# A change to a kernel

A Trainium2 kernel in Tile. Each change is traced through the code before it is run; then its result is given, and at the end why.

## The inputs

From the reference program:

~~~python
D_MODEL = 1024
BATCH = 1
SEQ = 256
DEPTH = 1
CHUNK = 64
CONV_A_GROUPS = 8
CONV_A_GROUP_DIM = D_MODEL // 16
CONV_A_DIM = CONV_A_GROUPS * CONV_A_GROUP_DIM
CONV_A_WIDTH = 3
DN_HEADS = 4
DN_HEAD_DIM = D_MODEL // 8
DN_DIM = DN_HEADS * DN_HEAD_DIM
DN_CONV_WIDTH = 4
MIX_DIM = CONV_A_DIM + DN_DIM
IN_PROJ_DIM = 3 * CONV_A_DIM + 4 * DN_DIM + 2 * DN_HEADS
N_GROUPS = 4
EXPERTS_PER_GROUP = 8
N_EXPERTS = N_GROUPS * EXPERTS_PER_GROUP
TOP_K = 2
EXPERT_FF = D_MODEL // 2
MOE_BLOCK = 128
EPS = 1e-6
DEPTH_2 = 2
N_EVEN = (DEPTH_2 + 1) // 2
N_ODD = DEPTH_2 // 2
RET_HEADS = 4
RET_DV = D_MODEL // 2 // RET_HEADS
RET_DK = RET_DV
ROPE_BASE = 10000.0
GLA_HEADS = 4
GLA_DV = D_MODEL // 2 // GLA_HEADS
GLA_DK = GLA_DV // 2
GLA_RANK = 16
GLA_TAU = 16.0
AB_IN = sum(AB_SIZES)
HGRN_DK = 128
HGRN_HEADS = D_MODEL // HGRN_DK
HGRN_DV = D_MODEL // HGRN_HEADS
C_IN = 4 * D_MODEL
D_FF = ((8 * D_MODEL // 3 + 255) // 256) * 256
N_EXPERTS_2 = 8
_drawn_inputs = setup_inputs
def setup_inputs(seed=0):
    out = dict(first_inputs(seed))
    for name, value in second_inputs(seed + 1).items():
        if name != "x":
            out[name + "_2"] = value
    return out
def setup_inputs(seed=0):
    import zlib
    import numpy as np
    out = dict(_drawn_inputs(seed))
    spreads = {}
    factors = {'norm_mix_g_2': 2.91,
     'norm_ffn_g_2': 9.13,
     'final_norm_g_2': 8.076,
     'gla_b_a2_2': 4.074,
     'ret_norm_g_2': 22.853,
     'gla_norm_g_2': 8.0,
     'hgrn_lb_logits_2': 8.0,
     'hgrn_norm_g_2': 30.417}
    for name, (base, spread) in spreads.items():
        noise = np.random.default_rng([zlib.crc32(name.encode()), seed]).standard_normal(out[name].shape)
        drawn = base * np.exp(spread * noise) if base else spread * noise
        out[name] = __import__('jax').numpy.asarray(drawn.astype(out[name].dtype))
    for name, factor in factors.items():
        out[name] = (out[name] * factor).astype(out[name].dtype)
    return out
~~~

## The kernel

This version passes the check below. Parts that the changes do not touch are left out, as marked.

~~~python
import math
from contextlib import ExitStack
import numpy as np
import concourse.bass as bass
import concourse.tile as tile
from concourse import mybir
from concourse.bass import ds
from concourse._compat import with_exitstack
F32 = mybir.dt.float32
F32R = mybir.dt.float32r
I32 = mybir.dt.int32
AF = mybir.ActivationFunctionType
ALU = mybir.AluOpType
AX = mybir.AxisListType
D = 1024
T = 256
KD = 8
# ... lines 18 to 24 left out
    ca.append(np.broadcast_to(np.arange(1, 129, dtype=f), (128, 128)))
# ... lines 26 to 34 left out
        same = (row // (2 * s)) == (col // (2 * s))
# ... lines 36 to 40 left out
        same = (row // s) == (col // s)
# ... lines 42 to 50 left out
        same = (j64 // (2 * s)) == (c64 // (2 * s))
# ... lines 52 to 102 left out
def kernel_body(ctx: ExitStack, tc: tile.TileContext, I, out: bass.AP, dbg=None, stop=None):
    nc = tc.nc
    dbg = dbg or {}
    PE, V, S, G = nc.tensor, nc.vector, nc.scalar, nc.gpsimd
    base = ctx.enter_context(tc.tile_pool(name="base", bufs=1))
    wraw = ctx.enter_context(tc.tile_pool(name="wraw", bufs=6))
    wsp = ctx.enter_context(tc.tile_pool(name="wsp", bufs=4))
    PSP, env = {}, {}
    PA = ctx.enter_context(tc.tile_pool(name="psa", bufs=2, space=bass.MemoryType.PSUM))
    PB = ctx.enter_context(tc.tile_pool(name="psb", bufs=2, space=bass.MemoryType.PSUM))
    PC = ctx.enter_context(tc.tile_pool(name="psc", bufs=4, space=bass.MemoryType.PSUM))
    def banks(**kinds):
        for kind, pools in kinds.items():
# ... lines 116 to 127 left out
    X = base.tile([128, 2, D], F32, name="X")
    xs = I["x"][0].rearrange("(t p) d -> p t d", p=128)
    CA = base.tile([128, 4 * 128 + 33], F32, name="CA")
# ... lines 131 to 134 left out
    ident = CA[:, 0:128]
# ... lines 136 to 138 left out
    iota = CA[:, 384:512]
# ... lines 140 to 145 left out
    def col(nm, i=0):
        o = _COL[nm] + i
        return COLS[:, o:o + 1]
    def col8(nm, i):
        return COLS[:, _COL[nm] + i:_COL[nm] + i + 8]
    small = ctx.enter_context(tc.tile_pool(name="small", bufs=2))
    b8 = ctx.enter_context(tc.tile_pool(name="b8", bufs=4))
    gbp = ctx.enter_context(tc.tile_pool(name="gbp", bufs=1))
    rtp = ctx.enter_context(tc.tile_pool(name="rtp", bufs=1))
    def big(dt=F32, name="b8"):
        return b8.tile([128, 2048], dt, name=name, tag="b8")
    def load_gain(src):
        gb = gbp.tile([128, D], F32, name="gb", tag="gb")
# ... lines 159 to 161 left out
        V.tensor_scalar(dst, ss, scale, EPS, op0=ALU.mult, op1=ALU.add)
# ... lines 163 to 169 left out
        return S.activation(junk, src, AF.Square, accum_out=ss[:, t, n:n + 1])
# ... lines 171 to 180 left out
        for _ in range(n):
            tc.keep_in_program_order(PE.matmul(ps[:, 0:128], src, src, start=True, stop=True, skip_group_check=True))
    class Norm:
        def __init__(self, gain, pools, prior=None):
            self.gb = load_gain(gain)
            self.rot = [pools, 0]
            self.prior = None
            if prior is not None:
                both = big()
                self.prior, self.Z = both[:, 0:D], both[:, D:]
                nc.gpsimd.dma_start(self.prior, bcast_rows(prior, D))
                G.tensor_tensor(self.gb, self.gb, self.prior, op=ALU.mult)
        def begin(self, at_once=False):
# ... lines 194 to 204 left out
            self.rs = small.tile([128, 2], F32, name="rs")
# ... lines 206 to 209 left out
        def stage(self, t, n):
            ns = slice(n * 512, n * 512 + 512)
            H, ss, junk = self.H, self.ss, self.junk
            c = slice(t, t + 1)
            rs = self.rs[:, c]
# ... lines 215 to 240 left out
            dg = base.tile([128, 128], F32, name=f"dg{t}")
# ... lines 242 to 249 left out
        def turn(self, t, dg, behind):
            for q in range(2):
# ... lines 252 to 259 left out
                self.done = split(self.xh[o], self.xl[o], ps.rearrange("p (c t) -> p c t", c=4), behind=behind)[0]
        def scale_prior(self):
            for t in range(2):
                queue_behind(rms_cols(self.rs1, self.ss1, t), self.rooted)
                G.tensor_tensor(X[:, t], X[:, t], self.prior, op=ALU.mult)
                G.tensor_scalar(X[:, t], X[:, t], self.rs1[:, t:t + 1], None, op0=ALU.mult)
# ... lines 266 to 273 stand in the diff
            G.tensor_tensor(self.rw, self.rw, gcol[:, :, None].to_broadcast([128, KD, n]), op=ALU.mult)
# ... lines 275 to 292 stand in the diff
                PE.transpose(ps[:, c * 128:c * 128 + 128], X[:, t, k * 128:(k + 1) * 128], ident)
            V.tensor_copy(HT[:, 4 * h:4 * h + 4, t * 128:t * 128 + 128], ps.rearrange("p (c t) -> p c t", c=4))
            if h == 0:
                rms_first(rs, self.ss, t)
                return
            self.rooted = None
            rms_cols(rs, self.ss, t)
            ps = bank("nt", self.rot)
            for k in range(KD):
# ... lines 302 to 320 stand in the diff
            assert shape == tuple(src.shape)
            return views
        return start_raw(src)
    def load_ahead(*srcs, after=None):
        for src in srcs:
            ring["ahead"].append((tuple(src.shape), start_raw(src, after)))
    def start_raw(src, after=None):
        if len(src.shape) == 4:
            srcs = [src[:, i] for i in range(src.shape[1])]
        else:
            rows = min(2048 // src.shape[2], src.shape[1])
# ... lines 332 to 342 stand in the diff
                tc.add_manual_dep(i.ins, after.ins.name, mybir.DependencyInfo(
                    mybir.DependencyClass.Sync, mybir.DependencyReason.DATA))
            views.append(v)
        return views
    def split_w(views, after=None):
# ... lines 348 to 352 left out
        for v in views:
            for i in range(0, v.shape[1], h):
# ... lines 355 to 357 left out
                _, lo_i = split(hi, lo, v[:, i:i + n, :], eng if after is not None or len(parts) < 3 else V, ring["behind"] if eng is G and len(parts) >= ring["free"] else None)
# ... lines 359 to 371 left out
    def proj_fm(w, c0, n, xh, xl, sink, parts=None):
# ... lines 373 to 401 left out
    def out_acc(acc, w, r0, nk, yh, yl, k0, first, last, nxt=None):
        raw = load_raw(w[r0:r0 + 128 * nk, :].rearrange("(k p) c -> p k c", p=128))
# ... lines 404 to 427 left out
        V.tensor_tensor(xs_, xs_, acc[t][n], op=ALU.add)
# ... lines 429 to 431 left out
        ps = bank()
        for f, sq in enumerate(tiles):
            PE.matmul(ps[0:n, 0:256], sel(f, n), sq, start=(f == 0), stop=(f == len(tiles) - 1))
        row = env["wk"].tile([8, 256], F32, name="ssrow", tag="NW")
        V.tensor_copy(row[0:n], ps[0:n, 0:256])
        pt = bank()
# ... lines 438 to 444 left out
    def mixer1(norm, nxt):
        es = ExitStack()
        banks(ps=[PA, PB], pj=[PC], acc=[PC])
        wk = es.enter_context(tc.tile_pool(name="p1", bufs=1))
        wk2 = es.enter_context(tc.tile_pool(name="p1b", bufs=2))
        env["sm"] = es.enter_context(tc.tile_pool(name="p1s", bufs=2))
# ... lines 451 to 463 left out
        G.tensor_tensor(SL, ones, U, op=ALU.subtract)
# ... lines 465 to 470 left out
        ps = bank()
# ... lines 472 to 477 left out
        ps = bank()
# ... lines 479 to 487 left out
        V.tensor_scalar(beta, beta, 1.0, None, op0=ALU.add)
# ... lines 489 to 494 left out
        V.scalar_tensor_tensor(a, a, 0.0, l1, op0=ALU.max, op1=ALU.add)
# ... lines 496 to 531 left out
            sq = wk2.tile([128, 4, 256], F32, name="tmp")
# ... lines 533 to 545 left out
        V.tensor_tensor(bk2, bk2, beta, op=ALU.mult)
# ... lines 547 to 626 left out
            sq = wk2.tile([128, 4, 256], F32, name="tmp")
# ... lines 628 to 649 left out
        V.tensor_tensor(so, pso, rq2, op=ALU.mult)
        V.tensor_scalar(so, so, 1.0 / 128, EPS, op0=ALU.mult, op1=ALU.add)
        V.reciprocal(so, so)
        V.tensor_tensor(so, so, rq2, op=ALU.mult)
# ... lines 654 to 666 left out
        ab = wk2.tile([128, 4, 256], F32, name="tmp")
# ... lines 668 to 681 left out
        V.tensor_tensor(ya, ya, ab, op=ALU.mult)
# ... lines 683 to 709 left out
        S.activation(e, e, AF.Exp, scale=-1.0)
        V.tensor_scalar(u, e, 1.0, None, op0=ALU.add)
        V.tensor_scalar(d, u, -1.0, None, op0=ALU.add)
        S.activation(u, u, AF.Ln)
        V.tensor_scalar(z, d, 0.0, None, op0=ALU.is_equal)
        V.tensor_scalar(d, d, 1e-30, None, op0=ALU.max)
        V.reciprocal(d, d)
        V.tensor_tensor(u, u, d, op=ALU.mult)
        V.tensor_tensor(u, u, z, op=ALU.add)
        V.tensor_tensor(u, u, e, op=ALU.mult)
        return u
    iom = base.tile([128, 32], F32, name="iom")
    def first_max(src, nm):
# ... lines 723 to 725 left out
        def last(v):
            return (v[:, :, None] if len(shape) == 3 else v[:, :, :, None]).to_broadcast(shape)
        mx = env["sm"].tile(shape[:-1], F32, name=nm + "_mx")
        V.reduce_max(mx, src, axis=AX.X)
        eq = env["sm"].tile(shape, F32, name=nm + "_eq")
        V.tensor_tensor(eq, src, last(mx), op=ALU.is_equal)
        V.tensor_tensor(eq, eq, io, op=ALU.mult)
        mn = env["sm"].tile(shape[:-1], F32, name=nm + "_mn")
        V.tensor_reduce(mn, eq, axis=AX.X, op=ALU.min)
        oh = env["sm"].tile(shape, F32, name=nm + "_oh")
        V.tensor_tensor(oh, io, last(mn), op=ALU.is_equal)
# ... lines 737 to 739 left out
    def strict_ones(wk, tag="SUr"):
# ... lines 741 to 744 left out
    def positions_in_expert(SUr, C, n, pos1):
        ps = bank()
# ... lines 747 to 752 left out
        V.scalar_tensor_tensor(pos1, ps[:, 0:2 * n].rearrange("p (t e) -> p t e", t=2), 1.0, C.bitcast(F32),
                               op0=ALU.add, op1=ALU.mult)
        return pc[:, 0:n]
    def largest_count(cnt):
        cm = env["sm"].tile([128, 1], F32, name="cm")
        V.reduce_max(cm, cnt, axis=AX.X)
# ... lines 759 to 773 stand in the diff
        V.tensor_scalar(Wo, pos1, float(cap), None, op0=ALU.is_gt)
        V.tensor_tensor(Wo, Wo, Wt, op=ALU.mult)
        cnt = sm.tile([128, 1], F32, name="cnt")
        V.memset(cnt, 1.0)
        with tc.For_i(0, n_e, 1) as e:
            oh = sm.tile([128, n_e], F32, name="oh_o")
# ... lines 780 to 784 left out
            V.tensor_scalar(cnt, cnt, 1.0, None, op0=ALU.add)
            def piece(src, i):
                G.dma_start(W[i % 2][:, None, :], src)
                return W[i % 2]
            for c in range(ff // 512):
                for t in range(2):
# ... lines 791 to 797 stand in the diff
                    hs = tmp(F32, "hs_o")
                    S.activation(hs, pg, AF.Silu)
                    V.tensor_tensor(hs, hs, pu, op=ALU.mult)
                    pt = bank()
                    for k in range(4):
                        PE.transpose(pt[:, k * 128:(k + 1) * 128], hs[:, k::4], ident)
# ... lines 804 to 814 left out
    def moe1(route, nxt):
        NE, CAP = 32, 32
        NQ = NE // 4
        es = ExitStack()
        banks(nt=[PA, PB], gu=[PA], py=[PB], ps=[PC])
        wk = es.enter_context(tc.tile_pool(name="m1", bufs=1))
        wk2 = es.enter_context(tc.tile_pool(name="m1b", bufs=2))
# ... lines 822 to 829 stand in the diff
            return w[e].rearrange("(p k) f -> p k f", k=KD)[:, 4 * h:4 * h + 4, :]
        def d_piece(e, h, by_rows):
            v = wd[e].rearrange("(p k) c -> p k c", k=4)
# ... lines 833 to 841 stand in the diff
        el = LG[:, :, 4:36].rearrange("p t (g e) -> p t g e", g=4)
        sm = env["sm"]
        m1, oh1 = first_max(el, "t1")
# ... lines 845 to 848 left out
        ohg8 = ohg[:, :, :, None].to_broadcast([128, 2, 4, 8])
        C = wk.tile([128, 2, NE], F32R, name="C")
        Wt = wk.tile([128, 2, NE], F32, name="Wt")
        V.tensor_tensor(rest, oh1, oh2, op=ALU.add)
# ... lines 853 to 867 stand in the diff
            S.activation(ge, ge, AF.Exp)
            gp = sm.tile([128, 2], F32, name="gp")
            tc.keep_in_program_order(V.reduce_sum(gp, ge, axis=AX.X))
# ... lines 871 to 886 left out
            for v, oh in ((s8, oh1), (m2, oh2)):
                tc.keep_in_program_order(V.tensor_tensor(v, v, den, op=ALU.mult))
                tc.keep_in_program_order(V.tensor_tensor(oh, oh, v[:, :, :, None].to_broadcast(g4), op=ALU.mult))
            tc.keep_in_program_order(V.tensor_tensor(Wt.rearrange("p t (g e) -> p t g e", g=4), oh1, oh2, op=ALU.add))
# ... lines 891 to 902 stand in the diff
                    raw = [load_raw(gu_piece(w, 4 * q + 2 * b + e, h))[0] for e in range(2)]
                    for k in range(4):
                        if before is not None and b == 0 and k % 2 == 0:
# ... lines 906 to 936 stand in the diff
            gt = wk.tile([128, 256], F32, name="gt_s")
# ... lines 938 to 943 stand in the diff
                        for e in range(2):
                            j = 2 * b + e
                            w = raw[e][:, kk, 512 * n:512 * n + 512] if len(ns) == 2 else raw[e][:, kk]
# ... lines 947 to 953 stand in the diff
                    PE.matmul(po, gt[:, t * 128:(t + 1) * 128], ys, start=True, stop=True)
                    xs_ = X[:, t, n * 512:(n + 1) * 512]
                    V.tensor_tensor(xs_, xs_, po, op=ALU.add)
                    if nx is not None:
# ... lines 958 to 970 left out
        places(0)
        weights()
# ... lines 973 to 984 stand in the diff
            hd = stage_h(hs)
            if q + 1 == NQ:
                nx = nxt and nxt()
                if nx is not None:
                    nx.begin()
                stage_down(q, hd, nx)
            else:
                if q % 2 == 0 and q + 2 < NQ:
# ... lines 993 to 998 stand in the diff
        ring["i"] = 0
        es.close()
    CAT_S = [64, 32, 16, 8, 4, 2, 1]
    class Hier:
        def __init__(self, wk, wk2):
            self.wk, self.wk2 = wk, wk2
            self.M = wk.tile([128, 12 * 128], F32R, name="Mh")
            nc.gpsimd.dma_start(self.M, I["c_m"])
            self.n = 0
            self.STs = [wk.tile([128, 384], F32, name=f"ST{i}") for i in range(2)]
            for z in self.STs:
                G.memset(z[64:128, 0:64], 0.0)
                G.memset(z[64:128, 256:320], 0.0)
            self.dm = wk.tile([128, 7, 64], F32, name="dm")
            nc.gpsimd.dma_start(self.dm, I["c_p2"][:, 0:448].rearrange("p (l c) -> p l c", l=7))
# ... lines 1014 to 1032 left out
        def scores(self, A, kq, p0, pn):
            ps = slice(p0, p0 + pn)
            ST = self.STs[self.n % 2]
# ... lines 1036 to 1042 left out
            dg = ST.rearrange("p (b c) -> p b c", b=3)
            S.copy(dg[0:64, 0:3:2, 64:128], far[0:64, 128:256].rearrange("p (b c) -> p b c", b=2))
            near = self.wk.tile([128, 2, 64], F32, name="NS")
# ... lines 1046 to 1077 left out
    def mixer2(norm, nxt):
        es = ExitStack()
        banks(dec=[PA], sc=[PB], ps=[PB], pj=[PC], acc=[PC])
        wk = es.enter_context(tc.tile_pool(name="p2", bufs=1))
        wk2 = es.enter_context(tc.tile_pool(name="p2b", bufs=2))
        env["sm"] = es.enter_context(tc.tile_pool(name="p2s", bufs=2))
# ... lines 1084 to 1086 left out
        first = split_w(load_raw(cols_of(w, 2048, 512)))
# ... lines 1088 to 1112 left out
        ps = bank()
# ... lines 1114 to 1118 left out
        ps = bank()
# ... lines 1120 to 1126 left out
        V.scalar_tensor_tensor(zg, zg, 0.0, l1, op0=ALU.min, op1=ALU.subtract)
# ... lines 1128 to 1139 left out
        V.tensor_scalar(ang, ang, invf, None, op0=ALU.mult)
        MAGIC = 12582912.0
        V.tensor_scalar(rn, ang, 1.0 / (2 * math.pi), None, op0=ALU.mult)
        V.tensor_scalar(rn, rn, MAGIC, None, op0=ALU.add)
# ... lines 1144 to 1155 left out
        V.tensor_scalar(SIN, SIN, sgn, None, op0=ALU.mult)
# ... lines 1157 to 1187 left out
        for h in range(4):
            f, p0 = h // 2, (h % 2) * 64
            ST = hier.scores(A[f], KQ[f], p0, 64)
# ... lines 1191 to 1217 left out
        wk2 = es.enter_context(tc.tile_pool(name="ff", bufs=2))
        xh, xl = norm.result()
        wg, wu, wd = I["ffn_w_gate_2"][0], I["ffn_w_up_2"][0], I["ffn_w_down_2"][0]
        ff = wg.shape[1]
# ... lines 1222 to 1243 left out
        for i, (c0, nf) in enumerate(blocks):
# ... lines 1245 to 1250 left out
    def mixer3(norm, nxt):
        es = ExitStack()
        banks(dec=[PA], sc=[PB], ps=[PB], pj=[PC], acc=[PC])
        wk = es.enter_context(tc.tile_pool(name="p3", bufs=1))
        wk2 = es.enter_context(tc.tile_pool(name="p3b", bufs=2))
        env["sm"] = es.enter_context(tc.tile_pool(name="p3s", bufs=2))
# ... lines 1257 to 1263 left out
        V.tensor_tensor(mx, L0, L1, op=ALU.max)
# ... lines 1265 to 1286 left out
        gcol = col("hgrn_norm_g_2")
# ... lines 1288 to 1326 left out
        def heads(g):
            SQ = gbp.tile([128, 4, 256], F32, name="SQ3", tag="gb")
            for i in range(4):
# ... lines 1330 to 1332 left out
                ST = hier.scores(A, KQ[h], 0, 128)
# ... lines 1334 to 1345 left out
        s0 = head_scales(heads(0))
# ... lines 1347 to 1356 left out
    def moe2(route, nxt):
        NE, CAP = 8, 96
        NS = CAP // 32
        es = ExitStack()
        banks(gu=[PC, PC, PA], ps=[PB])
        wk = es.enter_context(tc.tile_pool(name="m2", bufs=1))
        wk2 = es.enter_context(tc.tile_pool(name="m2b", bufs=2))
        wk3 = es.enter_context(tc.tile_pool(name="m2h", bufs=NS))
        env["sm"] = es.enter_context(tc.tile_pool(name="m2s", bufs=1))
# ... lines 1366 to 1379 stand in the diff
            v = wd[e, 2048:3584, :].rearrange("(c p r) d -> p c r d", c=4, r=3)
            return v[:, i - 8, 0:2] if i < 12 else v[:, 2 * (i - 12):2 * (i - 12) + 2, 2]
        def blocks(i):
            if i < 8:
# ... lines 1384 to 1393 stand in the diff
        neg = env["sm"].tile([128, 2, NE], F32, name="neg")
        V.scalar_tensor_tensor(neg, oh1, -3e38, LG, op0=ALU.mult, op1=ALU.add)
        m2_, oh2 = first_max(neg, "t2")
        C = wk.tile([128, 2, NE], F32R, name="C2")
        V.tensor_tensor(C, oh1, oh2, op=ALU.add)
# ... lines 1399 to 1406 stand in the diff
            tc.keep_in_program_order(V.tensor_scalar(m1, m2_, 1.0, None, op0=ALU.add))
            tc.keep_in_program_order(V.reciprocal(m1, m1))
            tc.keep_in_program_order(V.tensor_tensor(m2_, m2_, m1, op=ALU.mult))
            tc.keep_in_program_order(V.tensor_tensor(oh1, oh1, bc(m1, NE), op=ALU.mult))
            tc.keep_in_program_order(V.tensor_tensor(oh2, oh2, bc(m2_, NE), op=ALU.mult))
# ... lines 1412 to 1443 stand in the diff
            for t in range(2):
                PE.matmul(pt[:CAP, 256:257], P[:, t], Wt[:, t, e:e + 1], start=(t == 0), stop=(t == 1),
                          skip_group_check=True)
            gt = wk2.tile([128, 256], F32R, name="gt2")
            S.copy(gt[:CAP], pt[:CAP, :256])
# ... lines 1449 to 1483 stand in the diff
            pu = product(e, f, wu)
            for s in range(NS):
                V.tensor_tensor(hs[s][:, :W], hs[s][:, :W], pu[s][:, :W], op=ALU.mult)
            HT = wk.tile([128, 4, J, CAP], F32, name=f"hT{f}")
            def turn(s):
                pt = bank()
                for j in range(J):
                    v = hs[s][:, 256 * (j // 2) + j % 2:256 * (j // 2) + 256:2] if f == 0 else hs[s][:, j:W:3]
                    PE.transpose(pt[:, j * 128:(j + 1) * 128], v, ident)
                for c in range(4):
                    (S.copy if (s + c) % 2 else V.tensor_copy)(
                        HT[:, c, :, 32 * s:32 * s + 32],
                        pt[:, :J * 128].rearrange("p (j c s) -> p c j s", c=4, s=32)[:, c])
            for s in range(NS):
                todo.append(lambda s=s: turn(s))
            return HT.rearrange("p c j s -> p (c j) s")
        def down(e, HT):
            py = [bank("gu") for _ in range(NS)]
            raws = {}
            def mult(i, groups):
                for s in groups:
                    for n in range(2):
                        for r, (f, b) in enumerate(blocks(i)):
                            g = 32 * (2 * n + r)
                            PE.matmul(py[s][g:g + 32, :], HT[f][:, b, 32 * s:32 * s + 32],
                                      raws[i][:, r, n * 512:(n + 1) * 512], start=(i == 0), stop=(i == 13),
                                      skip_group_check=True)
# ... lines 1511 to 1528 left out
            def scatter(n, t):
                po = bank()
                PE.matmul(po, gt[:CAP, t * 128:(t + 1) * 128], yh[:CAP, n], start=True, stop=False)
                PE.matmul(po, gt[:CAP, t * 128:(t + 1) * 128], yl[:CAP, n], start=False, stop=True)
                xs_ = X[:, t, n * 512:(n + 1) * 512]
                V.tensor_tensor(xs_, xs_, po, op=ALU.add)
            for n in range(2):
# ... lines 1536 to 1566 stand in the diff
        xes.close()
        ring["pools"] = [wraw] * 6
        ring["i"] = 0
        es.close()
    def final_norm(g):
        gb = load_gain(g)
        H = big().rearrange("p (t d) -> p t d", t=2)
        Y = big().rearrange("p (t d) -> p t d", t=2)
        ss = small.tile([128, 2, 2], F32, name="ss")
        rs = small.tile([128, 2], F32, name="rs")
        ov = out[0].rearrange("(t p) d -> p t d", p=128)
        for n in range(2):
            ns = slice(n * 512, n * 512 + 512)
# ... lines 1580 to 1584 left out
        for t in range(2):
            rms_cols(rs, ss, t)
            for n in range(2):
                ns = slice(n * 512, n * 512 + 512)
# ... lines 1589 to 1591 left out
                else:
                    S.activation(Y[:, t, ns], Y[:, t, ns], AF.Copy, scale=rs[:, t:t + 1])
                (nc.scalar if n else nc.sync).dma_start(ov[:, t, ns], Y[:, t, ns])
    def done():
# ... lines 1596 to 1610 stand in the diff
    for i, (nm, phase, make) in enumerate(phases):
        if only is not None and nm != only:
            continue
        if cur is None:
# ... lines 1615 to 1619 left out
        made = []
# ... lines 1621 to 1624 left out
        last = i + 1 == len(phases) or stop == nm or only is not None
# ... lines 1626 to 1645 left out
~~~

## The check

Each version is built for the chip and then run in the instruction-level simulator with its race detector on. The run must end, and the outputs must be finite and agree with the reference within bounds. A version can fail by a data race, a semaphore race, a deadlock, NaN or inf, wrong values, a read of memory that it has not written, or a refusal by the build. The simulator fills memory that was never written with NaN and refuses most reads of bytes that still belong to an earlier tile. Tile gives a tile its slot at its first write; tiles of one tag take their slots in the order in which the code first writes them, while other ready work may be reordered; a deadlock over slots is found when the kernel is built.

## Change 1, to the kernel above

~~~diff
--- before.py
+++ after.py
@@ -266,8 +266,8 @@
         def result(self):
             return self.xh, self.xl
     class Route:
-        def __init__(self, src, n, gcol, gain, pools):
-            self.n, self.rot = n, [pools, 0]
+        def __init__(self, src, n, gcol, gain, pools, eighth):
+            self.n, self.rot, self.eighth = n, [pools, 0], eighth
             self.rw = rtp.tile([128, KD, 36], F32, name="rw")[:, :, :n]
             tc.keep_in_program_order(nc.gpsimd.dma_start(self.rw, src.rearrange("p (k c) -> p k c", k=KD)))
             self.gb = load_gain(gain)
@@ -275,18 +275,20 @@
         def begin(self):
             self.H = big().rearrange("p (t d) -> p t d", t=2)
             self.HT = big().rearrange("p (k t) -> p k t", k=KD)
-            self.Hh = big(F32R, "Hh").rearrange("p (t d) -> p t d", t=2)
-            self.Hl = big(F32R, "Hl").rearrange("p (t d) -> p t d", t=2)
             self.ss = small.tile([128, 2, 2], F32, name="ss")
             tc.keep_in_program_order(warm(AF.Sqrt, one1))
-            self.rs = small.tile([128, 2], F32, name="rs")
+            self.rs = rtp.tile([128, 2], F32, name="rs_r")
             self.junk = bank("nt", self.rot)
             self.LG = rtp.tile([128, 2, 36], F32, name="LG")[:, :, :self.n]
         def stage(self, t, h):
             H, HT, rs, n = self.H, self.HT, self.rs, self.n
             ns = slice(h * 512, h * 512 + 512)
             square_sums(X[:, t, ns], self.junk, self.ss, t, h)
-            (V if t else G).tensor_tensor(H[:, t, ns], X[:, t, ns], self.gb[:, ns], op=ALU.mult)
+            o, x, g = H[:, t, ns], X[:, t, ns], self.gb[:, ns]
+            if self.eighth:
+                o = H[:, t].rearrange("p (k q) -> p q k", k=KD)[:, h * 64:h * 64 + 64, :]
+                x, g = [v.rearrange("p (q k) -> p q k", k=KD) for v in (x, g)]
+            (V if t else G).tensor_tensor(o, x, g, op=ALU.mult)
             ps = bank("nt", self.rot)
             for c in range(4):
                 k = 4 * h + c
@@ -302,19 +304,12 @@
                 PE.matmul(ps[:, 0:n], HT[:, k, t * 128:t * 128 + 128], self.rw[:, k, :], start=(k == 0),
                           stop=(k == KD - 1))
             V.tensor_scalar(self.LG[:, t], ps[:, 0:n], rs[:, t:t + 1], None, op0=ALU.mult)
-        def halves(self):
-            H, Hh, Hl = self.H, self.Hh, self.Hl
-            for t in range(2):
-                S.mul(H[:, t], H[:, t], self.rs[:, t:t + 1])
-                S.copy(Hh[:, t], H[:, t])
-                self.made = G.tensor_tensor(Hl[:, t], H[:, t], Hh.bitcast(F32)[:, t], op=ALU.subtract)
-            return Hh, Hl
     def split(hi, lo, src, eng=None, behind=None):
         c = S.copy(hi, src)
         if behind is not None:
             queue_behind(c, behind)
         return c, (eng or V).tensor_tensor(lo, src, hi.bitcast(F32), op=ALU.subtract)
-    ring = {"pools": [wraw] * 6, "i": 0, "ahead": [], "once": [], "first": False, "behind": None, "free": 2}
+    ring = {"pools": [wraw] * 6, "i": 0, "ahead": [], "first": False, "behind": None, "free": 2}
     def load_raw(src):
         if ring["ahead"]:
             shape, views = ring["ahead"].pop(0)
@@ -332,11 +327,9 @@
             srcs = [src[:, i:i + rows] for i in range(0, src.shape[1], rows)]
         views = []
         for sv in srcs:
-            if ring["once"] and ring["i"] == len(ring["pools"]) + 2:
-                raw = ring["once"].pop().tile([128, 2048], F32, name="raw", tag="b8")
-            else:
-                raw = ring["pools"][ring["i"] % len(ring["pools"])].tile([128, 2048], F32, name="raw", tag="raw")
-                ring["i"] += 1
+            pool = ring["pools"][ring["i"] % len(ring["pools"])]
+            raw = pool.tile([128, 2048], F32, name="raw", tag="b8" if pool is b8 else "raw")
+            ring["i"] += 1
             v = raw[:, :sv.shape[1] * sv.shape[2]].rearrange("p (a b) -> p a b", a=sv.shape[1])
             i = nc.sync.dma_start(v, sv)
             if after is not None:
@@ -759,15 +752,18 @@
         ci = env["sm"].tile([128, 1], I32, name="ci")
         V.tensor_copy(ci, cm)
         return ci
-    def overflow_experts(n_e, cap, Hh, Hl, pos1, Wt, wg, wu, wd, ff, tmp, HT, W):
-        idr = tmp(F32R, "id_o")[:, 0:128]
-        S.copy(idr, ident)
+    def spare(dt, nm, tag):
+        return wsp.tile([128, 1024], dt, name=nm, tag=tag)
+    def overflow_experts(n_e, cap, route, pos1, Wt, wg, wu, wd, ff, tmp, HT, W):
+        by_chunk = "o (p k) f -> p (o k) f" if route.eighth else "o (k p) f -> p (o k) f"
+        dg = tmp(F32, "dg_o").rearrange("p (t s) -> p t s", t=4)
+        for t in range(2):
+            V.tensor_scalar(dg[:, t], ident, route.rs[:, t:t + 1], None, op0=ALU.mult)
         for k in range(KD):
             ps = bank()
             for t in range(2):
-                for i, src in enumerate((Hh, Hl)):
-                    PE.matmul(ps[:, t * 128:t * 128 + 128], src[:, t, k:D:KD], idr, start=(i == 0), stop=(i == 1),
-                              skip_group_check=True)
+                PE.matmul(ps[:, t * 128:t * 128 + 128], route.H[:, t, k * 128:(k + 1) * 128], dg[:, t], start=True,
+                          stop=True, skip_group_check=True)
             V.tensor_copy(HT[k], ps[:, 0:256])
         sm = env["sm"]
         Wo = sm.tile([128, 2, n_e], F32, name="Wo")
@@ -791,7 +787,7 @@
                     ts = slice(t * 128, t * 128 + 128)
                     pg, pu = bank(), bank()
                     for ps, w in ((pg, wg), (pu, wu)):
-                        rows = w[ds(e, 1)].rearrange("o (p k) f -> p (o k) f", k=KD)[:, :, c * 512:(c + 1) * 512]
+                        rows = w[ds(e, 1)].rearrange(by_chunk, k=KD)[:, :, c * 512:(c + 1) * 512]
                         for k in range(KD):
                             PE.matmul(ps, HT[k][:, ts], piece(rows[:, k:k + 1], k), start=(k == 0),
                                       stop=(k == KD - 1))
@@ -822,8 +818,8 @@
         env["sm"] = es.enter_context(tc.tile_pool(name="m1s", bufs=1))
         env["wk"] = wk
         xes = ExitStack()
-        xraw = xes.enter_context(tc.tile_pool(name="m1raw", bufs=5))
-        ring["pools"] = [wraw] * 6 + [xraw] * 5
+        xraw = xes.enter_context(tc.tile_pool(name="m1raw", bufs=8))
+        ring["pools"] = [wraw] * 6 + [xraw] * 8
         ring["i"] = 0
         wg, wu, wd = I["w_gate"][0], I["w_up"][0], I["w_down"][0]
         def gu_piece(w, e, h):
@@ -833,9 +829,7 @@
             return v[:, 2 * h:2 * h + 2, :] if by_rows else v[:, :, h * 512:(h + 1) * 512]
         def gu_order(q):
             return [(w, 4 * q + 2 * b + e, h) for w in (wg, wu) for b in range(2) for h in range(2) for e in range(2)]
-        first = gu_order(0)
-        ring["once"] = [b8]
-        load_ahead(*[gu_piece(*x) for x in first[:12]])
+        load_ahead(*[gu_piece(*x) for x in gu_order(0)])
         SUr = strict_ones(wk, "pw")
         LG = route.LG
         gl = LG[:, :, 0:4]
@@ -853,15 +847,16 @@
         V.tensor_tensor(C.rearrange("p t (g e) -> p t g e", g=4), rest, ohg8, op=ALU.mult)
         pos1 = wk.tile([128, 2, NE], F32, name="pos1")
         cnt = positions_in_expert(SUr, C, NE, pos1)
-        Hh, Hl = route.halves()
-        load_ahead(*[gu_piece(*x) for x in first[12:14]], after=route.made)
+        load_ahead(d_piece(0, 0, True))
         PO, XG = {}, {}
         def places(o):
-            PO[o] = wk2.tile([128, 2, 8, CAP], F32R, name="P")
+            PO[o] = wk2.tile([128, 2, 8, CAP], F32, name="P")
             for t in range(2):
                 V.tensor_tensor(PO[o][:, t], iota[:, None, :CAP].to_broadcast([128, 8, CAP]),
                                 pos1[:, t, 8 * o:8 * o + 8, None].to_broadcast([128, 8, CAP]), op=ALU.is_equal)
-            XG[o] = wk2.tile([128, KD, 256], F32, name="xg")
+                V.tensor_scalar(PO[o][:, t], PO[o][:, t], route.rs[:, t:t + 1], None, op0=ALU.mult)
+            x = [spare(F32, "xg", "whi").rearrange("p (k s) -> p k s", k=4) for _ in range(2)]
+            XG[o] = [x[k // 4][:, k % 4] for k in range(KD)]
         def weights():
             ge = sm.tile([128, 2, 4], F32, name="ge")
             tc.keep_in_program_order(V.tensor_tensor(ge, gl, bc(gmx, 4), op=ALU.subtract))
@@ -891,12 +886,13 @@
         def gather(o, kq):
             ps = bank()
             for k in range(2):
-                for h, src in ((0, Hh), (1, Hl)):
-                    for t in range(2):
-                        PE.matmul(ps[:, k * 256:(k + 1) * 256], src[:, t, 2 * kq + k:D:KD],
-                                  PO[o][:, t].rearrange("p e s -> p (e s)"), start=(t == 0 and h == 0 and k == 0),
-                                  stop=(t == 1 and h == 1), skip_group_check=True)
-            (S.copy if kq % 2 else V.tensor_copy)(XG[o][:, 2 * kq:2 * kq + 2, :], ps.rearrange("p (k s) -> p k s", k=2))
+                c = 128 * (2 * kq + k)
+                for t in range(2):
+                    PE.matmul(ps[:, k * 256:(k + 1) * 256], route.H[:, t, c:c + 128],
+                              PO[o][:, t].rearrange("p e s -> p (e s)"), start=(t == 0 and k == 0), stop=(t == 1),
+                              skip_group_check=True)
+            for k in range(2):
+                (S.copy if k else V.tensor_copy)(XG[o][2 * kq + k], ps[:, k * 256:(k + 1) * 256])
         def four(ps, xg, s0, w, q, before=None):
             for b in range(2):
                 for h in range(2):
@@ -906,31 +902,33 @@
                             before(4 * h + k)
                         for e in range(2):
                             j = 2 * b + e
-                            PE.matmul(ps[32 * j:32 * j + 32, :], xg[:, 4 * h + k, s0 + 32 * j:s0 + 32 * j + 32],
+                            PE.matmul(ps[32 * j:32 * j + 32, :], xg[4 * h + k][:, s0 + 32 * j:s0 + 32 * j + 32],
                                       raw[e][:, k], start=(h == 0 and k == 0), stop=(h == 1 and k == 3),
                                       skip_group_check=True)
         def stage_gu(q, before=None):
             xg, s0 = XG[q // 2], (q % 2) * 128
-            hs = wk2.tile([128, 512], F32, name="hs1")
+            hq = spare(F32, "hq", "wlo")
+            hs = hq[:, :512]
             pg = bank("gu")
             four(pg, xg, s0, wg, q, before)
             S.activation(hs, pg, AF.Silu)
             pu = bank("gu")
             four(pu, xg, s0, wu, q)
             V.tensor_tensor(hs, hs, pu, op=ALU.mult)
-            return hs
-        def stage_h(hs):
+            return hq
+        def stage_h(hq):
             pt = bank()
             for k in range(4):
-                PE.transpose(pt[:, k * 128:(k + 1) * 128], hs[:, k::4], ident)
-            hd = wk2.tile([128, 4, 128], F32, name="hd1")
+                PE.transpose(pt[:, k * 128:(k + 1) * 128], hq[:, k:512:4], ident)
+            hd = hq[:, 512:].rearrange("p (k s) -> p k s", k=4)
             V.tensor_copy(hd, pt.rearrange("p (k s) -> p k s", k=4))
             return hd
         def stage_down(q, hd, nx=None):
             pw = wk.tile([128, 2, 4, CAP], F32, name="pw", tag="pw")
-            o, c0 = q // 2, 4 * (q % 2)
-            V.tensor_tensor(pw, PO[o].bitcast(F32)[:, :, c0:c0 + 4, :],
-                            Wt[:, :, 4 * q:4 * q + 4, None].to_broadcast([128, 2, 4, CAP]), op=ALU.mult)
+            for t in range(2):
+                V.tensor_tensor(pw[:, t], iota[:, None, :CAP].to_broadcast([128, 4, CAP]),
+                                pos1[:, t, 4 * q:4 * q + 4, None].to_broadcast([128, 4, CAP]), op=ALU.is_equal)
+            V.tensor_tensor(pw, pw, Wt[:, :, 4 * q:4 * q + 4, None].to_broadcast([128, 2, 4, CAP]), op=ALU.mult)
             pt = bank()
             for t in range(2):
                 PE.transpose(pt[:, t * 128:(t + 1) * 128], pw[:, t].rearrange("p e s -> p (e s)"), ident)
@@ -938,6 +936,7 @@
             S.copy(gt, pt[:, :256])
             last = q + 1 == NQ
             py = [bank("py") for _ in range(2)]
+            yq = spare(F32, "yq", "wlo")
             def part(raw, b, ks, ns):
                 for kk, k in enumerate(ks):
                     for n in ns:
@@ -947,7 +946,7 @@
                             PE.matmul(py[n][32 * j:32 * j + 32, :], hd[:, k, 32 * j:32 * j + 32], w, start=(k == 0),
                                       stop=(k == 3), skip_group_check=True)
             def scatter(n):
-                ys = wk2.tile([128, 512], F32, name="ys", tag="ys")
+                ys = yq[:, n * 512:(n + 1) * 512]
                 S.copy(ys, py[n])
                 for t in range(2):
                     po = bank()
@@ -973,12 +972,13 @@
         ci = largest_count(cnt)
         hs = stage_gu(0, lambda k: gather(0, k // 2))
         cv = nc.values_load(ci[0:1, 0:1], min_val=0, max_val=T)
-        free = wk2.tile([128, KD, 256], F32, name="free", tag="xg")
-        fw = [wk2.tile([128, 4, 128], F32, name="hd1") for _ in range(2)]
+        free = [spare(F32, "free", "whi") for _ in range(2)]
+        fw = spare(F32, "fw", "wlo")
         with tc.If(cv > CAP):
-            overflow_experts(NE, CAP, Hh, Hl, pos1, Wt, wg, wu, wd, 512,
-                             lambda dt, nm: wk2.tile([128, 512], dt, name=nm, tag="ys"),
-                             [free[:, k] for k in range(KD)], [z.rearrange("p a b -> p (a b)") for z in fw])
+            overflow_experts(NE, CAP, route, pos1, Wt, wg, wu, wd, 512,
+                             lambda dt, nm: spare(dt, nm, "wlo")[:, :512],
+                             [free[k // 4][:, (k % 4) * 256:(k % 4) * 256 + 256] for k in range(KD)],
+                             [fw[:, :512], fw[:, 512:]])
         for q in range(NQ):
             if q % 2 == 0 and q + 2 < NQ:
                 places(q // 2 + 1)
@@ -993,6 +993,8 @@
                     for kq in range(4):
                         gather(q // 2 + 1, kq)
                 stage_down(q, hd)
+                if q + 2 == NQ:
+                    ring["pools"] = [wraw] * 6 + [xraw] * 8
                 hs = stage_gu(q + 1)
         xes.close()
         ring["pools"] = [wraw] * 6
@@ -1366,14 +1368,14 @@
         env["wk"] = wk
         xes = ExitStack()
         xraw = xes.enter_context(tc.tile_pool(name="m2raw", bufs=7))
-        ring["pools"] = [wraw] * 6 + [xraw] * 7
+        ring["pools"] = [wraw] * 6 + [xraw] * 7 + [b8] * 3
         ring["i"] = 0
         wg, wu, wd = I["moe_w_gate_2"][0], I["moe_w_up_2"][0], I["moe_w_down_2"][0]
         ff = wg.shape[2]
         WID, F0 = (512, 384), (0, 2048)
         assert ff == 3584
         def gu_src(w, e, f, k):
-            return w[e].rearrange("(p k) f -> p k f", k=KD)[:, k:k + 1, F0[f]:F0[f] + 4 * WID[f]]
+            return w[e].rearrange("(k p) f -> p k f", k=KD)[:, k:k + 1, F0[f]:F0[f] + 4 * WID[f]]
         def d_src(e, i):
             if i < 8:
                 return wd[e, 256 * i:256 * i + 256, :].rearrange("(p r) d -> p r d", r=2)
@@ -1384,10 +1386,7 @@
                 return [(0, 2 * i + r) for r in range(2)]
             return [(1, 3 * (i - 8) + r) for r in range(2)] if i < 12 else [(1, 6 * (i - 12) + 3 * u + 2) for u in
                                                                              range(2)]
-        ring["once"] = [b8, b8]
-        first = [gu_src(w, 0, 0, k) for w in (wg, wu) for k in range(KD)]
-        NA = 6 + 7
-        load_ahead(*first[:NA])
+        load_ahead(*[gu_src(w, 0, 0, k) for w in (wg, wu) for k in range(KD)])
         SUr = strict_ones(wk)
         LG = route.LG
         m1, oh1 = first_max(LG, "t1")
@@ -1399,8 +1398,6 @@
         Wt = wk.tile([128, 2, NE], F32, name="Wt2")
         pos1 = wk.tile([128, 2, NE], F32, name="pos2")
         cnt = positions_in_expert(SUr, C, NE, pos1)
-        Hh, Hl = route.halves()
-        load_ahead(*first[NA:NA + 2], after=route.made)
         def weights():
             tc.keep_in_program_order(V.tensor_tensor(m2_, m2_, m1, op=ALU.subtract))
             S.activation(m2_, m2_, AF.Exp)
@@ -1412,32 +1409,28 @@
             tc.keep_in_program_order(V.tensor_tensor(Wt, oh1, oh2, op=ALU.add))
         PO, XG, GTE = {}, {}, {}
         todo = []
-        def spare(dt, nm, tag):
-            return wsp.tile([128, 1024], dt, name=nm, tag=tag)
         def step(k=1):
             for _ in range(2 if k else 0):
                 if todo:
                     todo.pop(0)()
-        def places(o):
-            PO[o] = spare(F32R, "P2", "wlo")[:, :8 * CAP].rearrange("p (t e s) -> p t e s", t=2, e=4)
+        def places(g):
+            PO[g] = spare(F32, "P2", "wlo")[:, :4 * CAP].rearrange("p (t e s) -> p t e s", t=2, e=2)
             for t in range(2):
-                V.tensor_tensor(PO[o][:, t], iota[:, None, :CAP].to_broadcast([128, 4, CAP]),
-                                pos1[:, t, 4 * o:4 * o + 4, None].to_broadcast([128, 4, CAP]), op=ALU.is_equal)
-            if o == 0:
-                x = [spare(F32, "xg2", "whi") for _ in range(4)]
-                XG[o] = [x[k // 2][:, (k % 2) * 512:(k % 2) * 512 + 4 * CAP] for k in range(KD)]
-            else:
-                x = [big(F32, "xg2").rearrange("p (k s) -> p k s", k=4) for _ in range(2)]
-                XG[o] = [x[k // 4][:, k % 4, :4 * CAP] for k in range(KD)]
-        def gather(o, k):
+                for j in range(2):
+                    V.tensor_scalar(PO[g][:, t, j], iota[:, :CAP], pos1[:, t, 2 * g + j:2 * g + j + 1],
+                                    route.rs[:, t:t + 1], op0=ALU.is_equal, op1=ALU.mult)
+            x = [spare(F32, "xg2", "whi") for _ in range(2)]
+            XG[g] = [x[k // 4][:, (k % 4) * 256:(k % 4) * 256 + 2 * CAP] for k in range(KD)]
+        def gather(g, k):
             ps = bank()
             for t in range(2):
-                for h, src in ((0, Hh), (1, Hl)):
-                    PE.matmul(ps[:, :4 * CAP], src[:, t, k:D:KD], PO[o][:, t].rearrange("p e s -> p (e s)"),
-                              start=(t == 0 and h == 0), stop=(t == 1 and h == 1), skip_group_check=True)
-            (S.copy if k % 2 else V.tensor_copy)(XG[o][k], ps[:, :4 * CAP])
+                PE.matmul(ps[:, :2 * CAP], route.H[:, t, k * 128:(k + 1) * 128],
+                          PO[g][:, t].rearrange("p e s -> p (e s)"), start=(t == 0), stop=(t == 1))
+            (S.copy if k % 2 else V.tensor_copy)(XG[g][k], ps[:, :2 * CAP])
         def gates(e):
-            P = PO[e // 4].bitcast(F32)[:, :, e % 4]
+            P = wk.tile([128, 2, CAP], F32, name="P3")
+            for t in range(2):
+                V.tensor_scalar(P[:, t], iota[:, :CAP], pos1[:, t, e:e + 1], None, op0=ALU.is_equal)
             pt = bank()
             for t in range(2):
                 PE.transpose(pt[:CAP, t * 128:(t + 1) * 128], P[:, t], ident)
@@ -1449,35 +1442,29 @@
             gs = wk2.tile([128, 1], F32, name="gs2")
             V.tensor_copy(gs[:CAP], pt[:CAP, 256:257])
             GTE[e] = gt, gs
-        def product(e, f, w, before=None):
-            W, xg, s0 = WID[f], XG[e // 4], (e % 4) * CAP
+        def product(e, f, w):
+            W, xg, s0 = WID[f], XG[e // 2], (e % 2) * CAP
             ps = [bank("gu") for _ in range(NS)]
-            raws = {}
             def mult(k, groups):
                 for s in groups:
                     for c in range(4):
                         PE.matmul(ps[s][32 * c:32 * c + 32, :W], xg[k][:, s0 + 32 * s:s0 + 32 * s + 32],
                                   raws[k][:, c * W:(c + 1) * W], start=(k == 0), stop=(k == KD - 1),
                                   skip_group_check=True)
-            if before is None:
-                raws = {k: load_raw(gu_src(w, e, f, k))[0][:, 0] for k in range(KD)}
-                third(e, ps[2], lambda: [mult(k, [2]) for k in range(KD)])
+            raws = [load_raw(gu_src(w, e, f, k))[0][:, 0] for k in range(KD)]
+            third(e, ps[2], lambda: [mult(k, [2]) for k in range(KD)])
             for k in range(KD):
-                if before is not None:
-                    raws[k] = load_raw(gu_src(w, e, f, k))[0][:, 0]
-                (before or step)(k)
-                mult(k, range(NS if before is not None else 2))
+                step(k)
+                mult(k, range(2))
             return ps
         def third(e, ps, work):
             if ps is not None:
                 V.memset(ps, 0.0)
             with tc.If(CNT[e] > 64):
                 work()
-        def hidden(e, f, before=None, between=None):
+        def hidden(e, f):
             W, J = WID[f], (4, 3)[f]
-            pg = product(e, f, wg, before)
-            if between is not None:
-                between()
+            pg = product(e, f, wg)
             hs = [wk3.tile([128, 512], F32, name="hs2", tag="hs2") for _ in range(NS)]
             for s in range(NS):
                 S.activation(hs[s][:, :W], pg[s][:, :W], AF.Silu)
@@ -1536,31 +1523,31 @@
                 for t in range(2):
                     todo.append(lambda n=n, t=t: scatter(n, t))
         places(0)
+        ce = wk.tile([128, NE + 1], I32, name="ce")
+        V.tensor_copy(ce[:, :NE], cnt)
+        V.reduce_max(ce[:, NE:], ce[:, :NE], axis=AX.X)
         weights()
-        ci = largest_count(cnt)
-        ce = wk.tile([128, NE], I32, name="ce")
-        V.tensor_copy(ce, cnt)
-        CNT = {}
-        def overflow():
-            cv = nc.values_load(ci[0:1, 0:1], min_val=0, max_val=T)
-            flat = [spare(F32, "y2", "wlo") for _ in range(2)]
-            last = spare(F32, "y2", "wlo").rearrange("p (n c) -> p n c", n=2)
-            with tc.If(cv > CAP):
-                overflow_experts(NE, CAP, Hh, Hl, pos1, Wt, wg, wu, wd, ff,
-                                 lambda dt, nm: wk3.tile([128, 512], dt, name=nm, tag="hs2"),
-                                 [flat[k // 4][:, (k % 4) * 256:(k % 4) * 256 + 256] for k in range(KD)],
-                                 [last[:, i] for i in range(2)])
-            for e in range(NE):
-                CNT[e] = nc.values_load(ce[0:1, e:e + 1], min_val=0, max_val=T)
+        for k in range(KD):
+            gather(0, k)
+        _, CNT = nc.values_load_multi_w_load_instructions(
+            ce[0:1, :], min_val=0, max_val=T,
+            skip_runtime_bounds_check_because="the counts are compared with constants and address nothing")
+        flat = [spare(F32, "y2", "wlo") for _ in range(2)]
+        last = spare(F32, "y2", "wlo").rearrange("p (n c) -> p n c", n=2)
+        with tc.If(CNT[NE] > CAP):
+            overflow_experts(NE, CAP, route, pos1, Wt, wg, wu, wd, ff,
+                             lambda dt, nm: wk3.tile([128, 512], dt, name=nm, tag="hs2"),
+                             [flat[k // 4][:, (k % 4) * 256:(k % 4) * 256 + 256] for k in range(KD)],
+                             [last[:, i] for i in range(2)])
         for e in range(NE):
             todo.append(lambda e=e: gates(e))
-            if e == 3:
-                todo.append(lambda: places(1))
-                todo.extend(lambda k=k: gather(1, k) for k in range(KD))
-            HT = [hidden(e, f, (lambda k: gather(0, k)) if e + f == 0 else None, overflow if e + f == 0 else None)
-                  for f in range(2)]
+            if e % 2 and e + 1 < NE:
+                todo.append(lambda g=e // 2 + 1: places(g))
+                todo.extend(lambda g=e // 2 + 1, k=k: gather(g, k) for k in range(KD))
+            HT = [hidden(e, f) for f in range(2)]
             if e + 1 == NE:
                 tc.keep_in_program_order(warm(AF.Sqrt, one1))
+                ring["pools"] = [wraw] * 6 + [xraw] * 7
             down(e, HT)
         while todo:
             step()
@@ -1596,15 +1583,15 @@
         nc.sync.dma_start(out[0].rearrange("(t p) d -> p t d", p=128), X)
     def norm_of(g, pools, prior=None):
         return lambda: Norm(g, pools, prior)
-    def route_of(src, n, gcol, g):
-        return lambda: Route(src, n, gcol, g, [PA, PB])
+    def route_of(src, n, gcol, g, eighth):
+        return lambda: Route(src, n, gcol, g, [PA, PB], eighth)
     phases = (
         ("mixer1", mixer1, norm_of(I["mix_norm_g"], [PA, PB])),
-        ("moe1", moe1, route_of(I["rw1"], 36, col8("ffn_norm_g", 0), I["ffn_norm_g"])),
+        ("moe1", moe1, route_of(I["rw1"], 36, col8("ffn_norm_g", 0), I["ffn_norm_g"], True)),
         ("mixer2", mixer2, norm_of(I["norm_mix_g_2"][0:1], [PA, PB], I["final_norm_g"])),
         ("ffn", ffn2, norm_of(I["norm_ffn_g_2"][0:1], [PA, PB])),
         ("mixer3", mixer3, norm_of(I["norm_mix_g_2"][1:2], [PC])),
-        ("moe2", moe2, route_of(I["rw2"], 8, col8("norm_ffn_g_2", 8), I["norm_ffn_g_2"][1:2])),
+        ("moe2", moe2, route_of(I["rw2"], 8, col8("norm_ffn_g_2", 8), I["norm_ffn_g_2"][1:2], False)),
     )
     only = stop[5:] if stop is not None and stop.startswith("only:") else None
     cur = None
~~~

### Trace

**Step 1. Hunks in order.**
- `Route` takes `eighth`, drops `Hh`/`Hl` from b8, moves `rs` to `rtp` as `rs_r`, and writes `H` in chunk order when `eighth`.
- `halves` and `ring["once"]` go; `start_raw` may draw from b8 under tag `b8`.
- `spare` moves outward; `overflow_experts` takes `route`, uses a diagonal `dg_o`, and picks a weight layout through `by_chunk`.
- moe1: `m1raw` 5→8, 16 gate/up pieces and one down piece loaded ahead, `PO` in F32 scaled by `rs`; `xg`, `free` move to wsp `whi`, and `hq`, `yq`, `fw` to `wlo`; `pw` is rebuilt.
- moe2: ring of 6+7+3 b8, `(k p)` rows, groups of two experts, `P3`, `ce` with nine columns, one multi-load of counts.
- `route_of` passes True for moe1 and False for moe2.

**Step 2. Does the permuted `H` match the weights?**
For `eighth`, `o = H[:, t].rearrange("p (k q) -> p q k", k=KD)[:, h*64:h*64+64, :]`, and `x` is 512 columns read as (q k).
With h=0, q=0, k=3, source column 3 goes to position 3·128. With h=1, q=63, k=7, source 512+504+7=1023 goes to 7·128+127=1023.
Chunk k, row p therefore holds feature 8p+k, and `gu_piece` uses `"(p k) f -> p k f"`, row 8p+k. They agree.
For moe2 `H` is natural, chunk k holds 128k+p, and `gu_src` is now `(k p)`. `by_chunk` picks the same two layouts in the overflow path. The logits come from `PE.transpose(..., X[:, t, k * 128:...])`, which does not read `H`.

**Step 3. Is `rs` applied exactly once?**
`H` is X·gain without `rs`. In moe1 `places` makes the equality and then multiplies by `route.rs[:, t:t+1]`, so the gather gives rs·H. `stage_down` rebuilds `pw` from `iota` and `pos1`, without `rs`, before multiplying by `Wt`.
moe2 uses `op0=ALU.is_equal, op1=ALU.mult` with two `[P,1]` scalars, both fp32, which the Trainium skill's Vector engine page requires to share a dtype. `gates` builds its own unscaled `P3`. In overflow, H chunkᵀ times diag(rs) gives [feature, token] scaled by rs. Once on every path.

**Step 4. Who keeps `rs_r` and `H` alive?**
`rs_r` sits in `rtp` with one buffer and is written in `stage` through `rms_cols` before `places`. moe2's use of that tag comes after moe1's readers in code order. `H` occupies one b8 slot until the last gather; X changes in scatter, but `H` is a copy taken earlier.

**Step 5. PSUM flags in the new gathers.**
moe1: k=0,t=0 has start; k=0,t=1 adds; k=1,t=0 has no start and meets cleared bits in columns 256–511, so it overwrites; k=1,t=1 adds. That follows the PSUM page of the Trainium skill.
The overflow's two matmuls per bank each start, but each is a complete single-matmul group, and the second start clears only bits, leaving the first's data. The two evacuations (V then S) read one bank of one tile, and Tile orders two engines on one bank within a tensor.

**Step 6. Can `whi` in moe1 lock up? Four slots of 1024 floats.**
`XG[0]` takes two, `free` two inside the If. At q=0 `XG[1]` is first written by gather(1), after `free` ends. At q=2 `XG[2]` needs two: `XG[0]` was last read in stage_gu(1), at the end of trip q=1. At q=4 `XG[3]` takes those of `XG[1]`, last read in stage_gu(3). No cycle.

**Step 7. `wlo` in moe1.**
`hq`(0) is live across the If. Inside: `dg_o`, then `fw`, then the loop's temporaries. With `hq` and `fw` held, two slots remain for `tmp`, and the old `ys` tag, whose pool is `m1b` with bufs=2, also gave two. Lines 804–814 are left out, so their temporaries are not counted, but the number available to them is unchanged.
After that the order is yq0, hq1, yq1, hq2, …; `hq`(q) ends with stage_down(q), `yq`(q) with its scatter. At most three are live. `hd` is columns 512–1023 of `hq`, disjoint from `hs` at 0–511; `hq[:, k:512:4]` gives 128 columns.

**Step 8. Loads ahead in moe1.**
Sixteen `gu_order(0)` pieces go into 14 slots, then a down piece. Piece 15 waits for piece 1's release by stage_gu(0), which needs gathers but no later sync load. Consumption is w, b, h, e, the order of `gu_order`. The seventeenth is popped by stage_down(0): (128,2,1024) if it loads by rows. Lines 958–970 are left out; `len(ns) == 2` in `part` does index a by-rows view.
The late `ring["pools"]` assignment repeats the same 14.

**Step 9. The b8 ring in moe2.**
Four slots: `H`, and `HT` until the logits; raws 14–16 take the remaining two and then `HT`'s slot. Raw 16's wait is met by the router matmuls, already ahead of it. Each further b8 raw waits for its predecessor's product. Before the last `down` the ring becomes 13 without b8, so final_norm's two `big` tiles wait only for work that finishes.

**Step 10. Groups in moe2.**
e=1 queues places(1) and gather(1,0..7); e=3 gives group 2; e=5 group 3. `XG[e // 2]` is read by `product(2,0)`. Each product pops up to two items for k=1..7, 14 in all, and e=1 has four products, against roughly four scatters, ten gather items and the turns; so `XG[1]` exists in time.
`whi` holds `XG[g]` and `XG[g+1]`, four slots; `XG[2]` reuses `XG[0]`'s, last read at e=1. `wlo`: `P2`(0) ends with gather(0), before `flat` and `last` are filled; later `P2`(g) holds one slot beside down's tiles, where formerly `PO[0]` stayed to e=3. Indices: (k%4)·256+192 ≤ 1024, s0 ≤ 96, s0+96 ≤ 192.

**Step 11. Counts.**
`ce[:, :NE]` is copied before `reduce_max` writes column 8 from int32. The op is a maximum over counts ≤ 256, exact in fp32, so no accumulation is lost. `CNT[NE]` is the maximum, `CNT[e]` the counts. All nine are loaded before product(0), whose `third` now reads `CNT[0]`. Whether the multi-load takes these arguments is builder behaviour not shown; nothing printed contradicts it.

**Step 12. Space.**
moe1 drops xg 2×8, hs1, hd1 and ys 2×2 each, 28 KiB, and adds 24 KiB. moe2 adds `P3`, 768 bytes, and a few padded words, and loses `cm` and `ci`. The whole sum cannot be formed.

**Step 13. Weighing.**
No fault was followed to a failure. What remains is the multi-load call, the int32 maximum and the unseen `stage_down` load order. The riskiest new access is the b8 raw beside the still-live `H`; it closes through four b8 slots against `[b8] * 3` and the reset of `ring["pools"]` before the last `down`. The forecast is a pass.

Verdict before the run: it passes the check (chance of passing: 82 in 100).

### Result

The version deadlocked.

~~~text
DeadlockException: Deadlock detected!
Tile pw_2528 (needed by I-2529, InstTensorTensor from kernel.py::929) is waiting for a slot of tag 'pw' (without tag= or offset=, a tile's tag is its name) of pool 'm1' (bufs=1); all of that tag's slots are held by pw_2349.
Tile P_3100 (needed by I-3101, InstTensorTensor from kernel.py::855) is waiting for a slot of tag 'P' (without tag= or offset=, a tile's tag is its name) of pool 'm1b' (bufs=2); all of that tag's slots are held by P_2308, P_2703.
Tile dg_o_2121 (needed by I-2120, BassTileConditionalBlock from kernel.py::977) is waiting for a slot of tag 'wlo' of pool 'wsp' (bufs=4); only 1 of that tag's slots is held (by hq_2006), but this control-flow block can't start until as many are free as its body uses.
Tile raw_2564 (needed by I-2565, InstDMACopy from kernel.py::334) is waiting for a slot of tag 'raw' (without tag= or offset=, a tile's tag is its name) of pool 'wraw' (bufs=6); all of that tag's slots are held by raw_1968, raw_2361, raw_2371, raw_2373, raw_2552, raw_2554.
Tile raw_2616 (needed by I-2617, InstDMACopy from kernel.py::334) is waiting for a slot of tag 'raw' (without tag= or offset=, a tile's tag is its name) of pool 'm1raw' (bufs=8); all of that tag's slots are held by raw_2383, raw_2385, raw_2395, raw_2397, raw_2540, raw_2542, raw_2604, raw_2606.
If the tiles on a line above must be live at the same time, raise bufs= for their tag or give some of them another tag.
  line 1629, in kernel: with tile.TileContext(nc) as tc:
~~~

## Trying a fix

The `dg_o_2121` line is the root: the block at line 977, `with tc.If(cv > CAP):`, needs more free `wlo` slots than the three left while `hq_2006` holds one of four. In moe1 `dg_o`, `hs_o`, `fw` and likely left-out temporaries draw on `wlo`, so the body likely uses all four. `hq` of `stage_gu(0)` is filled before the block and read by `stage_h` after it; tiles of one tag take their slots in code order, on `wlo` and on the `ps` banks that the block and `stage_h` share, hence neither can go first. The `pw`, `P` and two `raw` lines likely follow. The change set this off by placing `hq` and the body's tiles under one tag. The repair must keep `wlo` empty across the block. `b8` holds only `H` then, once `HT` is dead, so `hq` of q=0 fits there without added space. moe2's body needs three `wlo` slots, with none held once `P2` ends.

~~~diff
--- before.py
+++ after.py
@@ -908,5 +908,5 @@
         def stage_gu(q, before=None):
             xg, s0 = XG[q // 2], (q % 2) * 128
-            hq = spare(F32, "hq", "wlo")
+            hq = spare(F32, "hq", "wlo") if q else big(F32, "hq")[:, :1024]
             hs = hq[:, :512]
             pg = bank("gu")
~~~

With `hq` of q=0 in `b8`, the block can take up to all four `wlo` slots. `H`, `HT` and this `hq` need three of four `b8` slots, and `stage_down(0)` ends it long before the next norm. Later `hq` tiles are written after the block. `whi` needs two slots beside `XG[0]`, which it has. No space is added. The remaining risk is a second fault in moe2's ring, its multi-load of counts, or values. Chance of passing: 77 in 100.

The patched version passed the check.

The run confirms that emptying `wlo` across the block ends the deadlock, and that nothing else fails the check. Together with the refusal it gives the body's slot count: three free `wlo` slots were too few and four are enough, so the body takes all four. The patched version was not run on a chip. The patch cures the fault. It gives up one `b8` slot while `hq` of q=0 lives. Keeping `wlo` empty across the block is not the only repair, as the try had it. Another place to mend is the `tmp` lambda, with a two-buffer tag of its own in `m1b`, as `ys` was; that would leave `fw` as the only printed tile of the body under `wlo`, but it adds 4 KiB per partition.

## Why change 1 failed

The message states the deciding rule: a block "can't start until as many are free as its body uses". A need of more than three follows from the refusal. Before the change, `hs1` carried the hidden values across the block, and `ys` capped the temporaries at two slots, with nothing that outlived the block under `ys` or `hd1`. Under `xg`, which the body used too, `XG[0]` and `free` made exactly the two slots.

On a chip. The build stops while the instructions are being ordered, so no program exists and nothing reaches a chip.

The trace in hindsight. Step 7 went wrong: "With `hq` and `fw` held, two slots remain for `tmp`". It took an equal number of slots for equal safety, as if the temporaries would rotate through whatever is left. It did not ask whether the block must have its slots before it starts.

The printed lines showed `hq` read after the block by `hd = stage_h(hs)`, and four `wlo` tiles inside it: `fw`, `dg_o`, and `hs_o` on two trips of `for t in range(2)`. Four tiles can take all four slots, which leaves none for `hq`.

Step 6's count for `whi` holds under the same rule: two of `XG[0]` and two of `free` make exactly four. Its place for the last read of `XG[0]` is wrong: `hs = stage_gu(q + 1)` runs `stage_gu(1)` at the end of trip q=0, not q=1. The slip is harmless, since the read comes earlier than the step says. Step 10 holds where it ends moe2's `P2` before `flat` and `last` are filled; that body has three `wlo` tiles, and its temporaries are under `hs2`. The patched version passed with both places unchanged. Step 13 named the b8 raws as the riskiest access and missed this block.

To carry over. When a change moves tiles used inside a `tc.If` body onto a tag shared with code outside, add the slots the body uses to those of tiles written before the block and read after it, and compare the sum with `bufs`. Where the body's slot count cannot be read, assume that it may use as many slots as it has tiles, up to `bufs`; rotation within the body does not make up a shortfall at its start.
